# A change to a kernel

A Trainium2 kernel in Tile for eight cores. Each change is traced through the code before it is run; then its result is given, and at the end why.

## The inputs

From the reference program:

~~~python
D_MODEL = 1024
BATCH = 1
SEQ = 1024
DEPTH = 1
N_NSA_HEADS = 8
NSA_KV_GROUPS = 2
NSA_HEAD_DIM = 64
CMP_LEN = 32
CMP_STRIDE = 16
CMP_HIDDEN = 256
SLC_BLOCK = 64
SLC_TOP_N = 16
WINDOW = 512
N_MLA_HEADS = 8
MLA_NOPE_DIM = 64
MLA_ROPE_DIM = 32
MLA_V_DIM = 64
MLA_Q_LORA = 256
MLA_KV_LORA = 128
ROPE_THETA = 10000.0
MIX_WIDTH = N_NSA_HEADS * NSA_HEAD_DIM + N_MLA_HEADS * MLA_V_DIM
D_FF = -(-8 * D_MODEL // (3 * 256)) * 256
D_PLE = 256
QBLK = 128
ALPHA = (2 * DEPTH) ** 0.25
BETA = (8 * DEPTH) ** -0.25
LN_EPS = 1e-5
RMS_EPS = 1e-6
NEG_INF = -1e30
FORCE_SCORE = 1e6
NSA_KV_W = NSA_KV_GROUPS * NSA_HEAD_DIM
IN_SPLITS = (N_NSA_HEADS * NSA_HEAD_DIM, NSA_KV_W, NSA_KV_W, NSA_KV_W, NSA_KV_W, NSA_KV_W, NSA_KV_W,
             3 * N_NSA_HEADS, MLA_Q_LORA, MLA_KV_LORA, MLA_ROPE_DIM)
D_IN = sum(IN_SPLITS)
kernel_name = 'hybrid_nsa_mla_deepnorm_block'
_first_inputs = setup_float32
_narrow_inputs = setup_float32
~~~

The reference program's inputs, by name, type and shape, before any split over the cores:

~~~text
x: bfloat16 [1, 1024, 1024]
p: bfloat16 [1, 1, 1024, 256]
w_in: bfloat16 [1, 1024, 1720]
w_ck1: bfloat16 [1, 2048, 256]
w_ck2: bfloat16 [1, 256, 64]
pos_ck: bfloat16 [1, 32, 64]
w_cv1: bfloat16 [1, 2048, 256]
w_cv2: bfloat16 [1, 256, 64]
pos_cv: bfloat16 [1, 32, 64]
mla_q_norm: bfloat16 [1, 256]
w_uq: bfloat16 [1, 256, 768]
mla_kv_norm: bfloat16 [1, 128]
w_ukv: bfloat16 [1, 128, 1024]
w_out: bfloat16 [1, 1024, 1024]
ln1_g: bfloat16 [1, 1024]
ln1_b: bfloat16 [1, 1024]
w_up: bfloat16 [1, 1024, 5632]
w_down: bfloat16 [1, 2816, 1024]
ln2_g: bfloat16 [1, 1024]
ln2_b: bfloat16 [1, 1024]
w_ple_gate: bfloat16 [1, 1024, 1024]
w_ple: bfloat16 [1, 256, 1024]
ln3_g: bfloat16 [1, 1024]
ln3_b: bfloat16 [1, 1024]
~~~

## The kernel

This version passes the check below.

~~~python
import numpy as np
import ml_dtypes
import concourse.bass as bass
import concourse.tile as tile
from concourse import mybir
BF = mybir.dt.bfloat16
F32 = mybir.dt.float32
FH = mybir.dt.float16
AF = mybir.ActivationFunctionType
ALU = mybir.AluOpType
AX = mybir.AxisListType.X
GROUP = [list(range(8))]
ALPHA = 2.0 ** 0.25
NEG = -1e30
VN_F = 136
VM_F = 66
def input_shard_spec():
    rows = ("core_a", "core_b", "hbm")
    return {"x": (None, rows, None), "p": (None, None, rows, None)}
def _tables():
    bf = ml_dtypes.bfloat16
    T = 1024
    pos = np.arange(T, dtype=np.float32)
    inv = (np.float32(10000.0) ** (-np.arange(16, dtype=np.float32) / np.float32(16))).astype(np.float32)
    ang = pos[:, None] * inv[None, :]
    cos, sin = np.cos(ang), np.sin(ang)
    rope = np.concatenate([cos, cos, -sin, sin], axis=1).astype(np.float32)
    kpos = np.arange(T)
    kaug = np.zeros((2, 64, T), np.float32)
    for i in range(2):
        kaug[i, 0] = (kpos // 128) * 128
        kaug[i, 1] = kpos % 128
        kaug[i, 2] = 1
        kaug[i, 32 + i] = 1
    cend = np.arange(64) * 16 + 31
    caug = np.zeros((64, 64), np.float32)
    caug[0] = (cend // 128) * 128
    caug[1] = cend % 128
    caug[2] = 1
    caug[34] = 1
    qaug = np.zeros((8, 32, T), np.float32)
    for h in range(8):
        s = 2.0 ** -(h + 1)
        qaug[h, 0] = s
        qaug[h, 1] = s
        qaug[h, 2] = -s * (kpos // 128) * 128
    q = np.arange(128)
    causal_s = np.where(q[None, :] > q[:, None], NEG, 0.0)
    win_s = np.where(q[None, :] <= q[:, None], NEG, 0.0)
    tt = np.arange(T)
    cm = (cend[None, :] <= tt[:, None]) & (np.arange(64)[None, :] < 63)
    cmp_s = np.where(cm, 0.0, NEG).reshape(8, 128, 64).transpose(1, 0, 2).reshape(128, 512)
    cmp_t = np.where(cm.T, 0.0, NEG)
    hi = np.float32(np.asarray(ALPHA, np.float32).astype(bf))
    lo = np.float32(ALPHA) - hi
    sq = np.concatenate([causal_s, causal_s.T, win_s, win_s.T, cmp_s], axis=1)
    valid = (tt >= 31).astype(np.float32).reshape(8, 128).T
    return dict(
        idt=np.concatenate([np.eye(128), np.eye(128) * hi, np.eye(128) * lo], axis=1).astype(bf),
        rope=rope.astype(np.float16),
        kaug=kaug.astype(bf),
        caug=caug.astype(bf),
        qaug=qaug.reshape(8 * 32, T).astype(bf),
        sq=sq.astype(bf),
        cmpt=cmp_t.astype(bf),
        valid=np.ascontiguousarray(valid),
    )
def mix(tiles, pieces):
    n = 0
    for i, (scores, values) in enumerate(tiles):
        scores()
        upto = len(pieces) * (i + 1) // len(tiles)
        for f in pieces[n:upto]:
            f()
        n = upto
        if i:
            tiles[i - 1][1]()
    return [tiles[-1][1]]
def kernel(tc, ins, outs):
    nc = tc.nc
    tabs = {k: nc.inline_tensor(np.ascontiguousarray(v), name="tab_" + k) for k, v in _tables().items()}
    dep = mybir.DependencyInfo(mybir.DependencyClass.Sync, mybir.DependencyReason.DATA)
    def after(inst, other):
        tc.add_manual_dep(inst.ins, other.ins.name, dep, reason="order of loads")
    order = tc.manual_schedule(engines={mybir.EngineType.PE, mybir.EngineType.DVE, mybir.EngineType.Activation, mybir.EngineType.SP})
    order.__enter__()
    x = ins["x"][0]
    w_in = ins["w_in"][0].rearrange("(k p) n -> p k n", p=128)
    w_up = ins["w_up"][0].rearrange("(k p) n -> p k n", p=128)
    w_down = ins["w_down"][0].rearrange("(j p) n -> p j n", p=128)
    w_gate = ins["w_ple_gate"][0].rearrange("(k p) n -> p k n", p=128)
    w_ple = ins["w_ple"][0].rearrange("(k p) n -> p k n", p=128)
    keep = tc.alloc_tile_pool(name="keep", bufs=1)
    ones = keep.tile([128, 1], BF, name="ones")
    bigw = tc.alloc_tile_pool(name="bigw", bufs=1)
    ps = tc.alloc_tile_pool(name="ps", bufs=1, space=bass.MemoryType.PSUM)
    def bank(tag, dt=F32, shape=(128, 512)):
        return ps.tile(list(shape), dt, name=tag, tag=tag, bufs=2)
    xT = keep.tile([128, 8, 128], BF, name="xT")
    ident = keep.tile([128, 3, 128], BF, name="ident")
    MT = keep.tile([128, 8, 128], BF, name="MT")
    mhalf = keep.tile([128, 2], F32, name="mhalf")
    lnr = keep.tile([32, 128], BF, name="lnr")
    lnc = keep.tile([128, 32], F32, name="lnc")
    pr = keep.tile([128, 256], BF, name="pr")
    prT = keep.tile([128, 2, 128], BF, name="prT")
    nc.gpsimd.memset(mhalf[:], -0.5)
    wout = bigw.tile([128, 8, 1024], BF, name="wout", tag="wout")
    chunks = [(j, min(4, 22 - j)) for j in range(0, 22, 4)]
    wup = [bigw.tile([128, 8, 2, 512], BF, name="wup%d" % c, tag="wup%d" % c) for c in range(3)]
    att = tc.alloc_tile_pool(name="att", bufs=1)
    sq = att.tile([128, 512 + 512], BF, name="sq")
    masks = {n: sq[:, 128 * i:128 * (i + 1)] for i, n in enumerate(("cs", "ct", "ws", "wt"))}
    idm = ident[:, 0, :]
    cmps = sq[:, 512:1024].rearrange("p (b c) -> p b c", b=8)
    cmpt = att.tile([64, 1024], BF, name="cmpt")
    valid = att.tile([128, 8], F32, name="valid")
    N3 = att.tile([128, 3, 1024], BF, name="N3")
    C2 = att.tile([128, 2, 528], BF, name="C2")
    VN = att.tile([128, 8, VN_F], BF, name="VN")
    VM = att.tile([128, 8, VM_F], BF, name="VM")
    M2 = att.tile([128, 2, 1024], FH, name="M2")
    KC = att.tile([128, 64], BF, name="KC")
    VC = att.tile([64, 65], BF, name="VC")
    wc1 = att.tile([128, 2, 16, 256], BF, name="wc1")
    wc2 = att.tile([128, 2, 2, 64], BF, name="wc2")
    posr = att.tile([32, 2, 2, 64], BF, name="posr")
    idh = att.tile([128, 128], FH, name="idh")
    wk = tc.alloc_tile_pool(name="wk", bufs=1)
    Am = [wk.tile([128, 4, 128], FH, name="Am%d" % i) for i in range(2)]
    An = [wk.tile([128, 4, 128], BF, name="An%d" % i) for i in range(2)]
    gate = wk.tile([128, 8, 3], F32, name="gate")
    om = wk.tile([128, 8, 128], BF, name="om")
    SO = wk.tile([128, 8, 128], BF, name="SO")
    sel = wk.tile([128, 128], BF, name="sel")
    own = wk.tile([128, 1024], BF, name="own")
    R = wk.tile([128, 2, 2, 4], F32, name="R")
    okay = wk.tile([128, 16], BF, name="okay")
    low = wk.tile([1, 1], F32, name="low")
    flag = wk.tile([1, 1], mybir.dt.int32, name="flag")
    def score(qap, kap, hf, A, col, lo):
        parts = wk.tile([128, 4, 2], F32, name="parts", tag="parts", bufs=2)
        steps = []
        def piece(i, qb, cur, k):
            n = 128 * len(cur)
            s = bank("s")
            mm = []
            if lo and cur[0] == qb - 4:
                mm.append((0, "ws"))
            if cur[-1] == qb:
                mm.append((n - 128, "cs"))
            nc.tensor.matmul(s[:, 0:n], lhsT=qap(qb), rhs=kap(cur[0] * 128, n), start=True, stop=not mm)
            for jx, (o, m) in enumerate(mm):
                nc.tensor.matmul(s[:, o:o + 128], lhsT=idm, rhs=masks[m], start=False, stop=jx == len(mm) - 1)
            if hf:
                nc.vector.tensor_reduce(out=parts[:, i, k:k + 1], in_=s[:, 0:n], axis=AX, op=ALU.max)
            else:
                nc.vector.tensor_reduce(out=A[:, i, col:col + 1], in_=s[:, 0:n], axis=AX, op=ALU.max, negate=True)
        for i in range(4):
            qb = 4 * hf + i
            blocks = list(range(max(0, qb - 4) if lo else 0, qb + 1))
            h = min(4, (len(blocks) + 1) // 2) if hf else 4
            for k, cur in enumerate(c for c in (blocks[:h], blocks[h:]) if c):
                steps.append(lambda i=i, qb=qb, cur=cur, k=k: piece(i, qb, cur, k))
        if hf:
            steps.append(lambda: nc.vector.tensor_reduce(out=A[:, :, col], in_=parts[:], axis=AX, op=ALU.max, negate=True))
        return steps
    def put_max(A, dst, hf):
        dt = A[:].dtype
        p = bank("s", dt, (128, 4, 128))
        for i in range(4):
            nc.tensor.transpose(p[:, i, :], A[:, i, :], idh[:] if dt == FH else idm)
        nc.vector.tensor_copy(out=dst[96:128, 0, hf * 512:(hf + 1) * 512], in_=p[96:128, :, :].rearrange("p a b -> p (a b)"))
    def packs(hf, lo):
        if hf == 0:
            return [[[(0, 0, 4)], [(1, 1, 3), (3, 3, 1)]], [[(2, 2, 2)]]]
        if lo:
            return [[[(3, 4, 4)], [(4, 4, 4)]], [[(2, 4, 3), (0, 4, 1)], [(5, 5, 3), (7, 7, 1)]], [[(1, 4, 2), (6, 6, 2)]]]
        return [[[(0, 4, 4)], [(1, 4, 4)]], [[(2, 4, 4)], [(3, 4, 4)]], [[(4, 4, 4)], [(5, 5, 3), (7, 7, 1)]], [[(6, 6, 2)]]]
    def attend(qap, kap, vap, hf, lo, fin):
        hold = []
        out = []
        def scores(tiles, where):
            st = bank("st", F32, (128, 1024))
            pT = wk.tile([128, 1024], BF, name="pT", tag="pT", bufs=4)
            for bi, banks in enumerate(tiles):
                off = 512 * bi
                for kb, q0, n in banks:
                    mm = []
                    if q0 == kb:
                        mm.append((0, "ct"))
                    if lo and q0 <= kb + 4 < q0 + n:
                        mm.append(((kb + 4 - q0) * 128, "wt"))
                    nc.tensor.matmul(st[:, off:off + n * 128], lhsT=kap(kb * 128, 128), rhs=qap(q0 * 128, n * 128), start=True, stop=not mm)
                    for jx, (o, m) in enumerate(mm):
                        nc.tensor.matmul(st[:, off + o:off + o + 128], lhsT=idm, rhs=masks[m], start=False, stop=jx == len(mm) - 1)
                    for i in range(n):
                        where.append((kb, q0 + i, pT[:, off + i * 128:off + (i + 1) * 128]))
                    off += n * 128
            nc.scalar.activation(out=pT[:, 0:off], in_=st[:, 0:off], func=AF.Exp)
        def values(where, last):
            first = not hold
            if first:
                hold.append(bank("o", F32, (128, 4, 128)))
            o = hold[0]
            for jx, (kb, q, p) in enumerate(where):
                nc.tensor.matmul(o[:, q - 4 * hf, 0:65], lhsT=p, rhs=vap(kb), start=first and jx == 0, stop=last and jx == len(where) - 1)
            if last:
                fin(o)
        all_ = packs(hf, lo)
        for ti, tiles in enumerate(all_):
            where = []
            out.append((lambda tiles=tiles, where=where: scores(tiles, where),
                        lambda where=where, ti=ti: values(where, ti == len(all_) - 1)))
        return out
    def scale_out(o, hf, g, dst):
        r = wk.tile([128, 4], F32, name="r", tag="r", bufs=4)
        inv = R[:, hf, g - 1, :] if g else r[:]
        nc.vector.reciprocal(out=inv, in_=o[:, :, 64])
        if g is not None:
            nc.vector.tensor_tensor(out=r[:], in0=inv, in1=gate[:, 4 * hf:4 * hf + 4, g], op=ALU.mult)
        nc.vector.tensor_tensor(out=dst, in0=o[:, :, 0:64], in1=r[:].unsqueeze(2).to_broadcast([128, 4, 64]), op=ALU.mult)
    def own_scores(hf):
        h = slice(hf * 512, (hf + 1) * 512)
        for i in range(2):
            nc.vector.tensor_tensor(out=own[64 * i:64 * i + 64, h], in0=N3[0:64, 0, h], in1=N3[0:64, 1 + i, h], op=ALU.mult)
    def shift_rows(hf, stand_in, exact):
        s = bank("s")
        h = slice(hf * 512, (hf + 1) * 512)
        if stand_in:
            nc.tensor.matmul(s[:], lhsT=sel[:], rhs=own[:, h], start=True, stop=not exact)
        if exact:
            for i in range(4):
                nc.tensor.matmul(s[:, i * 128:(i + 1) * 128], lhsT=An[hf][:, i, :], rhs=idm, start=i == 0 and not stand_in, stop=i == 3)
        nc.vector.tensor_copy(out=N3[96:128, 0, h], in_=s[96:128, :])
    def check():
        nc.vector.tensor_scalar(out=okay[:], in0=R[:].rearrange("p a b c -> p (a b c)"), scalar1=1e-30, scalar2=None, op0=ALU.is_ge)
        s = bank("s")
        nc.tensor.matmul(s[0:1, 0:16], lhsT=ones[:], rhs=okay[:], start=True, stop=True)
        nc.vector.tensor_reduce(out=low[:], in_=s[0:1, 0:16], axis=AX, op=ALU.min)
        nc.vector.tensor_scalar(out=flag[:], in0=low[:], scalar1=127.5, scalar2=None, op0=ALU.is_lt)
    def s_mla(hf):
        return score(lambda qb: M2[:, 0, qb * 128:(qb + 1) * 128], lambda c, n: M2[:, 1, c:c + n], hf, Am[hf], 96, False)
    def t_mla(hf):
        return attend(lambda c, n: M2[:, 0, c:c + n], lambda c, n: M2[:, 1, c:c + n], lambda kb: VM[:, kb, 0:65], hf, False,
                      lambda o: scale_out(o, hf, None, om[:, 4 * hf:4 * hf + 4, 64:128]))
    qb_ = lambda qb: N3[:, 0, qb * 128:(qb + 1) * 128]
    def s_slc(hf):
        return score(qb_, lambda c, n: N3[:, 1, c:c + n], hf, An[hf], 96, False)
    def s_win(hf):
        return score(qb_, lambda c, n: N3[:, 2, c:c + n], hf, An[hf], 97, True)
    def s_cmp(hf):
        s = bank("s")
        for i in range(4):
            qb = 4 * hf + i
            nc.tensor.matmul(s[:, i * 64:(i + 1) * 64], lhsT=qb_(qb), rhs=KC[:], start=True, stop=False)
            nc.tensor.matmul(s[:, i * 64:(i + 1) * 64], lhsT=idm, rhs=cmps[:, qb, :], start=False, stop=True)
        nc.vector.tensor_reduce(out=An[hf][:, :, 98], in_=s[:, 0:256].rearrange("p (a b) -> p a b", a=4), axis=AX, op=ALU.max, negate=True)
    qt = lambda c, n: N3[:, 0, c:c + n]
    ot = [[wk.tile([128, 4, 64], F32, name="ot%d%d" % (hf, i)) for i in range(3)] for hf in range(2)]
    def t_slc(hf):
        return attend(qt, lambda c, n: N3[:, 1, c:c + n], lambda kb: VN[:, kb, 0:65], hf, False,
                      lambda o: scale_out(o, hf, 1, ot[hf][1][:]))
    def t_cmp(hf):
        hold = []
        def scores():
            st = bank("st", F32, (128, 1024))
            nc.tensor.matmul(st[0:64, 0:512], lhsT=KC[:], rhs=qt(hf * 512, 512), start=True, stop=False)
            nc.tensor.matmul(st[0:64, 0:512], lhsT=idm[0:64, 0:64], rhs=cmpt[:, hf * 512:(hf + 1) * 512], start=False, stop=True)
            pT = wk.tile([64, 512], BF, name="pTc", tag="pTc", bufs=2)
            hold.append(pT)
            nc.scalar.activation(out=pT[:], in_=st[0:64, 0:512], func=AF.Exp)
        def values():
            o = bank("o", F32, (128, 4, 128))
            for i in range(4):
                nc.tensor.matmul(o[:, i, 0:65], lhsT=hold[0][:, i * 128:(i + 1) * 128], rhs=VC[:], start=True, stop=True)
            scale_out(o, hf, 0, ot[hf][0][:])
            combine(hf)
        return [(scores, values)]
    def t_win(hf):
        def fin(o):
            scale_out(o, hf, 2, ot[hf][2][:])
            nc.gpsimd.tensor_tensor(out=ot[hf][2][:], in0=ot[hf][1][:], in1=ot[hf][2][:], op=ALU.add)
        return attend(qt, lambda c, n: N3[:, 2, c:c + n], lambda kb: VN[:, kb, 65:130], hf, True, fin)
    def combine(hf):
        nc.vector.tensor_tensor(out=om[:, 4 * hf:4 * hf + 4, 0:64], in0=ot[hf][0][:], in1=ot[hf][2][:], op=ALU.add)
    def flip(hf):
        p = bank("s", BF, (128, 4, 128))
        for i in range(4):
            nc.tensor.transpose(p[:, i, :], om[:, 4 * hf + i, :], idm)
        nc.scalar.copy(out=SO[:, 4 * hf:4 * hf + 4, :], in_=p[:])
    def compress():
        hb = wk.tile([128, 4, 1], F32, name="hb")
        u = wk.tile([128, 4, 64], F32, name="u")
        w = wk.tile([128, 4, 64], F32, name="w")
        hT = wk.tile([128, 4, 64], BF, name="hT")
        hold = []
        def part(kv, half):
            if not hold:
                hold.append(bank("o"))
                nc.tensor.matmul(hold[0][:, 0:260], lhsT=idm, rhs=zero[:], start=True, stop=False)
            ph = hold[0]
            c0 = (kv * 2 + half) * 65
            for l in range(16):
                c = l if l < 8 else l + 8
                e = c0 + (l >= 8)
                nc.tensor.matmul(ph[:, e:e + 64], lhsT=wc1[:, kv, l, half * 128:(half + 1) * 128], rhs=C2[:, kv, c:c + 8 * 63 + 1:8],
                                 start=False, stop=kv + half == 2 and l == 15)
        def gelu():
            h4 = hold[0][:, 0:260].rearrange("p (a b) -> p a b", a=4)
            nc.vector.tensor_reduce(out=hb[:], in_=h4[:, :, 0::64], axis=AX, op=ALU.add)
            nc.vector.tensor_tensor(out=u[:], in0=h4[:, :, 1:65], in1=hb[:].to_broadcast([128, 4, 64]), op=ALU.add)
            nc.gpsimd.tensor_tensor(out=w[:], in0=u[:], in1=u[:], op=ALU.mult)
            nc.gpsimd.tensor_scalar(out=w[:], in0=w[:], scalar1=0.044715, scalar2=1.0, op0=ALU.mult, op1=ALU.add)
            nc.gpsimd.tensor_tensor(out=w[:], in0=w[:], in1=u[:], op=ALU.mult)
            nc.scalar.activation(out=w[:], in_=w[:], func=AF.Tanh, scale=0.7978845608028654)
            nc.gpsimd.tensor_scalar(out=w[:], in0=w[:], scalar1=0.5, scalar2=0.5, op0=ALU.mult, op1=ALU.add)
            nc.gpsimd.tensor_tensor(out=hT[:], in0=w[:], in1=u[:], op=ALU.mult)
        def out():
            pkv = bank("o")
            for half in range(2):
                nc.tensor.matmul(pkv[0:64, 0:64], lhsT=wc2[:, 0, half, :], rhs=hT[:, half, :], start=half == 0, stop=half == 1)
            for half in range(2):
                nc.tensor.matmul(pkv[0:64, 64:128], lhsT=hT[:, 2 + half, :], rhs=wc2[:, 1, half, :], start=half == 0, stop=half == 1)
            nc.vector.tensor_copy(out=KC[0:64, :], in_=pkv[0:64, 0:64])
            nc.vector.tensor_copy(out=VC[:, 0:64], in_=pkv[0:64, 64:128])
            nc.vector.memset(VC[:, 64:65], 1.0)
        return [lambda kv=kv, half=half: part(kv, half) for kv in range(2) for half in range(2)] + [gelu], [out]
    def gates():
        nc.scalar.activation(out=gate[:], in_=VN[:, :, 130:133], func=AF.Tanh, scale=0.5)
        nc.vector.tensor_scalar(out=gate[:], in0=gate[:], scalar1=0.5, scalar2=0.5, op0=ALU.mult, op1=ALU.add)
        nc.vector.tensor_tensor(out=gate[:, :, 0], in0=gate[:, :, 0], in1=valid[:], op=ALU.mult)
    pj = tc.alloc_tile_pool(name="pj", bufs=1, side="right")
    xr = pj.tile([128, 1024], BF, name="xr")
    rope = pj.tile([128, 64], FH, name="rope")
    win = pj.tile([128, 8, 1720], BF, name="win")
    wuq = pj.tile([128, 2, 768], BF, name="wuq")
    wukv = pj.tile([128, 1024], BF, name="wukv")
    gb = pj.tile([3, 128], BF, name="gb")
    gf = pj.tile([128, 3], F32, name="gf")
    idle = pj.tile([128, 512], BF, name="idle")
    def warm(n, rhs):
        d = bank("s")
        for i in range(n):
            nc.tensor.matmul(d[:], lhsT=rhs[:, 0:128] if len(rhs.shape) == 2 else ident[:, 0, :], rhs=rhs, start=True, stop=True)
    flight = []
    def load(out, in_, first=None, depth=3):
        d = nc.sync.dma_start(out=out, in_=in_)
        if first is not None:
            after(d, first)
        if len(flight) >= depth:
            after(d, flight[-depth])
        flight.append(d)
    pid_s = nc.sync.partition_id()
    nc.sync.dma_start(out=xr[:], in_=x)
    nc.scalar.dma_start(out=ident[:].rearrange("p a b -> p (a b)"), in_=tabs["idt"][:, :])
    nc.sync.dma_start(out=win[:, 0:4, 1304:1720], in_=w_in[:, 0:4, 1304:1720])
    nc.sync.dma_start(out=win[:, 4:8, 1304:1720], in_=w_in[:, 4:8, 1304:1720])
    nc.scalar.dma_start(out=gb[0:2, :], in_=ins["mla_q_norm"][0].rearrange("(k p) -> k p", p=128))
    nc.scalar.dma_start(out=gb[2:3, :], in_=ins["mla_kv_norm"][0:1, :])
    nc.scalar.dma_start(out=wukv[:], in_=ins["w_ukv"][0])
    nc.sync.dma_start(out=wuq[:], in_=ins["w_uq"][0].rearrange("(k p) n -> p k n", p=128))
    nc.sync.dma_start(out=rope[:], in_=tabs["rope"][bass.ds(pid_s * 128, 128), :])
    for c0, c1_ in ((512, 896), (896, 1304)):
        for k in (0, 4):
            load(win[:, k:k + 4, c0:c1_], w_in[:, k:k + 4, c0:c1_])
    for k in (0, 4):
        load(win[:, k:k + 4, 0:512], w_in[:, k:k + 4, 0:512])
    load(sq[:], tabs["sq"][:, :])
    load(N3[64:128, 1:3, :], tabs["kaug"].rearrange("a p t -> p a t"))
    nc.sync.dma_start(out=N3[64:96, 0, :], in_=tabs["qaug"][bass.ds(pid_s * 32, 32), :])
    for i, n in enumerate(("pos_ck", "pos_cv")):
        nc.sync.dma_start(out=posr[:, i, :, :], in_=ins[n][0].unsqueeze(1).to_broadcast([32, 2, 64]))
    nc.sync.dma_start(out=KC[64:128, :], in_=tabs["caug"][:, :])
    nc.sync.dma_start(out=valid[:], in_=tabs["valid"][:, :])
    nc.sync.dma_start(out=wc2[:, 0, :, :], in_=ins["w_ck2"][0].rearrange("(l p) n -> p l n", p=128))
    nc.sync.dma_start(out=wc2[:, 1, :, :], in_=ins["w_cv2"][0].rearrange("(l p) n -> p l n", p=128))
    load(cmpt[:], tabs["cmpt"][:, :])
    for i, n in enumerate(("ln1_g", "ln1_b", "ln2_g", "ln2_b")):
        nc.sync.dma_start(out=lnr[8 * i:8 * i + 8, :], in_=ins[n][0].rearrange("(k p) -> k p", p=128))
    nc.sync.dma_start(out=pr[:], in_=ins["p"][0, 0])
    SN = pj.tile([64, 8, 3, 128], BF, name="SN")
    SC = pj.tile([128, 8, 2, 64], BF, name="SC")
    SVN = pj.tile([128, 8, VN_F], BF, name="SVN")
    SVM = pj.tile([128, 8, VM_F], BF, name="SVM")
    SM = pj.tile([96, 8, 2, 128], FH, name="SM")
    nc.vector.memset(idle[:], 0.0)
    nc.vector.memset(ones[:], 1.0)
    nc.gpsimd.memset(SVM[:], 1.0)
    nc.gpsimd.memset(SVN[:], 1.0)
    nc.gpsimd.memset(M2[96:128, :, :], 0.0)
    nc.gpsimd.memset(M2[96:97, 1, :], 1.0)
    nc.gpsimd.memset(N3[96:128, 0, :], 0.0)
    zero = wk.tile([128, 260], BF, name="zero")
    nc.vector.memset(sel[:], 0.0)
    nc.vector.memset(sel[0:64, 96:97], -1.0)
    nc.vector.memset(sel[64:128, 97:98], -1.0)
    for t in Am + An + [zero]:
        nc.gpsimd.memset(t[:], 0.0)
    warm(5, idle[:])
    nc.vector.tensor_copy(out=idh[:], in_=idm)
    pt = bank("s", BF, (128, 8, 128))
    for k in range(8):
        nc.tensor.transpose(pt[:, k, :], xr[:, k * 128:(k + 1) * 128], idm)
    nc.vector.tensor_copy(out=xT[:, 0:4, :], in_=pt[:, 0:4, :])
    nc.vector.tensor_copy(out=xT[:, 4:8, :], in_=pt[:, 4:8, :])
    warm(5, idle[:])
    def featT(dst, cols):
        for k in range(8):
            nc.tensor.matmul(dst, lhsT=win[:, k, cols:cols + 128], rhs=xT[:, k, :], start=(k == 0), stop=(k == 7))
    def tok(dst, c0, n):
        for k in range(8):
            nc.tensor.matmul(dst, lhsT=xT[:, k, :], rhs=win[:, k, c0:c0 + n], start=(k == 0), stop=(k == 7))
    def positions():
        pp = bank("o", BF, (128, 2, 32))
        for i in range(2):
            nc.tensor.transpose(pp[:, i, :], posr[:, i, :, :].rearrange("p a b -> p (a b)"), idm[0:32, 0:32])
        for d in range(2):
            for c in range(2):
                nc.vector.tensor_copy(out=C2[64 * d:64 * d + 64, :, 520 * c:520 * c + 8], in_=pp[64 * d:64 * d + 64, :, 16 * c + d:16 * c + 16:2])
    pg_ = bank("o", BF, (128, 1024))
    nc.tensor.transpose(pg_[:, 0:3], gb[:], idm[0:3, 0:3])
    nc.vector.tensor_copy(out=gf[:], in_=pg_[:, 0:3])
    latT = pj.tile([128, 3, 128], FH, name="latT")
    sqT = pj.tile([128, 3, 128], BF, name="sqT")
    rs = pj.tile([128, 2], F32, name="rs")
    rstd = pj.tile([128, 2], F32, name="rstd")
    rq = pj.tile([128, 1], F32, name="rq")
    qs = pj.tile([128, 9, 96], FH, name="qs")
    ks_ = pj.tile([128, 8, 96], FH, name="ks_")
    def latents(dst, i0, n):
        for i in range(n):
            featT(dst[:, i, :], 1304 + 128 * (i0 + i))
        nc.scalar.activation(out=sqT[:, i0:i0 + n, :], in_=dst[:, 0:n, :], func=AF.Square)
        for i in range(n):
            nc.vector.tensor_scalar(out=latT[:, i0 + i, :], in0=dst[:, i, :], scalar1=gf[:, i0 + i:i0 + i + 1], scalar2=None, op0=ALU.mult)
    def scale_of(c, i0, n):
        for i in range(n):
            nc.tensor.matmul(pk[:, 64 + c:65 + c], lhsT=sqT[:, i0 + i, :], rhs=ones[:], start=(i == 0), stop=(i == n - 1))
        nc.vector.tensor_scalar(out=rs[:, c:c + 1], in0=pk[:, 64 + c:65 + c], scalar1=1.0 / (128 * n), scalar2=1e-6, op0=ALU.mult, op1=ALU.add)
        nc.gpsimd.tensor_tensor(out=rstd[:, c:c + 1], in0=rs[:, c:c + 1], in1=mhalf[:, 0:1], op=ALU.pow)
    plk = bank("o", F32, (128, 4, 128))
    plq = bank("o", F32, (128, 4, 128))
    pk = bank("s")
    pv = bank("st", F32, (128, 1024))
    pq = bank("st", F32, (128, 1024))
    latents(plk, 2, 1)
    tok(pk[:, 0:32], 1688, 32)
    nc.vector.tensor_copy(out=qs[:, 8, 64:96], in_=pk[:, 0:32])
    latents(plq, 0, 2)
    scale_of(1, 2, 1)
    for i in range(2):
        nc.tensor.matmul(pv[:, i * 512:(i + 1) * 512], lhsT=latT[:, 2, :], rhs=wukv[:, i * 512:(i + 1) * 512], start=True, stop=True)
    scale_of(0, 0, 2)
    for i in range(2):
        nc.tensor.matmul(pq[:, 0:512], lhsT=latT[:, i, :], rhs=wuq[:, i, 0:512], start=(i == 0), stop=(i == 1))
    for i in range(2):
        nc.tensor.matmul(pq[:, 512:768], lhsT=latT[:, i, :], rhs=wuq[:, i, 512:768], start=(i == 0), stop=(i == 1))
    pv3 = pv[:].rearrange("p (h d) -> p h d", h=8)
    pq3 = pq[:, 0:768].rearrange("p (h d) -> p h d", h=8)
    nc.vector.tensor_scalar(out=ks_[:, :, 0:64], in0=pv3[:, :, 0:64], scalar1=rstd[:, 1:2], scalar2=None, op0=ALU.mult)
    nc.vector.tensor_scalar(out=rq[:], in0=rstd[:, 0:1], scalar1=96.0 ** -0.5, scalar2=None, op0=ALU.mult)
    nc.scalar.activation(out=qs[:, 0:8, 64:96], in_=pq3[:, :, 64:96], func=AF.Copy, scale=rq[:, 0:1])
    nc.scalar.activation(out=qs[:, 0:8, 0:64], in_=pq3[:, :, 0:64], func=AF.Copy, scale=rq[:, 0:1])
    nc.scalar.activation(out=SVM[:, :, 0:64], in_=pv3[:, :, 64:128], func=AF.Copy, scale=rstd[:, 1:2])
    ra = pj.tile([128, 9, 32], FH, name="ra")
    rb = pj.tile([128, 9, 32], FH, name="rb")
    bc = lambda ap, n: ap.unsqueeze(1).to_broadcast([128, 9, n])
    nc.vector.tensor_tensor(out=ra[:], in0=qs[:, :, 64:96], in1=bc(rope[:, 0:32], 32), op=ALU.mult)
    nc.vector.tensor_tensor(out=rb[:, :, 0:16], in0=qs[:, :, 80:96], in1=bc(rope[:, 32:48], 16), op=ALU.mult)
    nc.vector.tensor_tensor(out=rb[:, :, 16:32], in0=qs[:, :, 64:80], in1=bc(rope[:, 48:64], 16), op=ALU.mult)
    nc.vector.tensor_tensor(out=qs[:, :, 64:96], in0=ra[:], in1=rb[:], op=ALU.add)
    nc.vector.tensor_copy(out=ks_[:, :, 64:96], in_=qs[:, 8, 64:96].unsqueeze(1).to_broadcast([128, 8, 32]))
    pca = bank("o", F32, (128, 4, 128))
    pcb = bank("o", F32, (128, 4, 128))
    featT(pca[:, 0, :], 512)
    featT(pcb[:, 0, :], 640)
    tq = bank("s", FH, (128, 8, 128))
    tk = [bank("st", FH, (128, 2048)), bank("s", FH, (128, 1024))]
    for h in range(8):
        nc.tensor.transpose(tq[0:96, h, :], qs[:, h, :], idh[:])
    for h in range(8):
        nc.tensor.transpose(tk[h // 4][0:96, (h % 4) * 128:(h % 4 + 1) * 128], ks_[:, h, :], idh[:])
    nc.vector.tensor_copy(out=SM[:, :, 0, :], in_=tq[0:96, :, :])
    smdone = nc.scalar.copy(out=SM[:, 0:4, 1, :], in_=tk[0][0:96, 0:512].rearrange("p (h t) -> p h t", h=4))
    nc.vector.tensor_copy(out=SM[:, 4:8, 1, :], in_=tk[1][0:96, 0:512].rearrange("p (h t) -> p h t", h=4))
    featT(pca[:, 1, :], 768)
    cctx = tc.collective(replica_groups=GROUP, shared_outs=[N3[0:64], C2[:, :, 8:520], VN[:], VM[:], M2[0:96]], sems=5)
    cc = cctx.__enter__()
    sm = cc.sems
    i0 = cc.remote_dma_broadcast_einops(M2[0:96, :, :].rearrange("p s (r t) -> p s r t", r=8), SM[:], remote_sem=sm[0], rearrange="R p S s t -> S p s R t")
    i1 = cc.remote_dma_broadcast_einops(VM[:], SVM[:], remote_sem=sm[1], rearrange="R p S f -> S p R f")
    cc.wait_inc(sm[0], i0, acquire=[M2[0:96]])
    cc.wait_inc(sm[1], i1, acquire=[VM[:]])
    def load_wc1(pieces, first):
        for i, half in pieces:
            l = slice(8 * half, 8 * half + 8)
            load(wc1[:, i, l, :], ins[("w_ck1", "w_cv1")[i]][0].rearrange("(l p) n -> p l n", p=128)[:, l, :], first, depth=2)
    load_wc1([(0, 0)], smdone)
    featT(pcb[:, 1, :], 1024)
    cT = pj.tile([128, 2, 2, 64], BF, name="cT")
    kT = pj.tile([128, 2, 128], BF, name="kT")
    tV = pj.tile([128, 280], BF, name="tV")
    nc.scalar.copy(out=cT[:, 0, :, :], in_=pca[:, 0, :].rearrange("p (t e) -> p e t", e=2))
    nc.vector.tensor_copy(out=cT[:, 1, :, :], in_=pcb[:, 0, :].rearrange("p (t e) -> p e t", e=2))
    nc.scalar.copy(out=kT[:, 0, :], in_=pca[:, 1, :])
    for g in range(2):
        for par in range(2):
            nc.vector.tensor_copy(out=SC[64 * par:64 * par + 64, 4 * g:4 * g + 4, :, :],
                                  in_=cT[64 * g:64 * g + 64, :, par, :].unsqueeze(1).to_broadcast([64, 4, 2, 64]))
    pt3 = bank("s")
    tok(pt3[:, 0:152], 1152, 152)
    tok(pt3[:, 152:280], 896, 128)
    nc.vector.tensor_copy(out=kT[:, 1, :], in_=pcb[:, 1, :])
    nc.scalar.copy(out=tV[:], in_=pt3[:, 0:280])
    for g in range(2):
        nc.vector.tensor_copy(out=SN[:, 4 * g:4 * g + 4, 1:3, :], in_=kT[64 * g:64 * g + 64, :, :].unsqueeze(1).to_broadcast([64, 4, 2, 128]))
    m1, m0 = s_mla(1), s_mla(0)
    pqn = [bank("o", F32, (128, 4, 128)), bank("s", F32, (128, 4, 128))]
    for i in range(4):
        featT(pqn[i // 2][:, i % 2, :], 128 * i)
    nc.scalar.activation(out=SN[:, 0:4:2, 0, :], in_=pqn[0][0:64, 0:2, :], func=AF.Copy, scale=0.125)
    nc.scalar.activation(out=SN[:, 1:4:2, 0, :], in_=pqn[0][64:128, 0:2, :], func=AF.Copy, scale=0.125)
    nc.vector.tensor_scalar(out=SN[:, 4::2, 0, :], in0=pqn[1][0:64, 0:2, :], scalar1=0.125, scalar2=None, op0=ALU.mult)
    sndone = nc.vector.tensor_scalar(out=SN[:, 5::2, 0, :], in0=pqn[1][64:128, 0:2, :], scalar1=0.125, scalar2=None, op0=ALU.mult)
    for g in range(2):
        nc.vector.tensor_copy(out=SVN[:, 4 * g:4 * g + 4, 0:64], in_=tV[:, 152 + 64 * g:216 + 64 * g].unsqueeze(1).to_broadcast([128, 4, 64]))
        nc.vector.tensor_copy(out=SVN[:, 4 * g:4 * g + 4, 65:129], in_=tV[:, 64 * g:64 + 64 * g].unsqueeze(1).to_broadcast([128, 4, 64]))
    nc.vector.tensor_copy(out=SVN[:, :, 130:133], in_=tV[:, 128:152].rearrange("p (h c) -> p h c", c=3))
    i3 = cc.remote_dma_broadcast_einops(N3[0:64, :, :].rearrange("p s (r t) -> p s r t", r=8), SN[:], remote_sem=sm[3], rearrange="R p S s t -> S p s R t")
    i4 = cc.remote_dma_broadcast_einops(VN[:], SVN[:], remote_sem=sm[4], rearrange="R p S f -> S p R f")
    i2 = cc.remote_dma_broadcast_einops(C2[:, :, 8:520].rearrange("p s (r t) -> p s r t", r=8), SC[:], remote_sem=sm[2], rearrange="R p S s t -> S p s R t")
    cc.wait_inc(sm[3], i3, acquire=[N3[0:64]])
    cc.wait_inc(sm[4], i4, acquire=[VN[:]])
    cc.wait_inc(sm[2], i2, acquire=[C2[:, :, 8:520]])
    cctx.__exit__(None, None, None)
    pj.release()
    load_wc1([(0, 1), (1, 0), (1, 1)], sndone)
    late = tc.alloc_tile_pool(name="late", bufs=1, side="right")
    wup += [late.tile([128, 8, 2, 512], BF, name="wup%d" % c) for c in range(3, 6)]
    wo = ins["w_out"][0]
    for g in range(2):
        for half in range(2):
            r = 512 * g + 256 * half
            load(wout[64 * g:64 * g + 64, 4 * half:4 * half + 4, :], wo[r:r + 256, :].rearrange("(h p) n -> p h n", p=64))
    def load_up(c, first=None):
        j, n = chunks[c]
        for g in range(2):
            b = 2816 * g + j * 128
            for k in range(0, 8, 4):
                load(wup[c][:, k:k + 4, g, 0:n * 128], w_up[:, k:k + 4, b:b + n * 128], first)
    for c in range(4):
        load_up(c)
    c1, c2 = compress()
    pm = lambda A, dst, hf: [lambda: put_max(A[hf], dst, hf)]
    pm = lambda A, dst, hf: [lambda: put_max(A[hf], dst, hf)]
    nil = lambda t: [(lambda: None, t[0])]
    for f in m1[:8] + [lambda: own_scores(1), lambda: shift_rows(1, True, False), positions, gates]:
        f()
    tail = mix(t_slc(1), m1[8:] + [lambda: own_scores(0), lambda: shift_rows(0, True, False)] + m0 + pm(Am, M2, 1))
    tail = mix(nil(tail) + t_win(1), pm(Am, M2, 0) + c1[:3])
    tail = mix(nil(tail) + t_mla(1), c1[3:])
    tail = mix(nil(tail) + t_slc(0) + t_win(0), c2 + [lambda: s_cmp(1), lambda: s_cmp(0)])
    tail = mix(nil(tail) + t_mla(0), [lambda: shift_rows(1, True, True), lambda: shift_rows(0, True, True), check])
    tail = mix(nil(tail) + t_cmp(1) + t_cmp(0), [])
    tail[0]()
    redo = nc.values_load(flag[0:1, 0:1], min_val=0, max_val=1)
    def exact_rows(hf):
        nc.vector.memset(N3[96:128, 0, hf * 512:(hf + 1) * 512], 0.0)
        for f in s_slc(hf) + s_win(hf):
            f()
        shift_rows(hf, False, True)
    with tc.If(redo != 0, preferred_fallthrough_block=False):
        for hf in range(2):
            exact_rows(hf)
            mix(t_slc(hf) + t_win(hf), [])[0]()
            combine(hf)
    flip(1)
    flip(0)
    plc = bank("o", BF, (128, 1024))
    nc.tensor.transpose(plc[:, 0:32], lnr[:], idm[0:32, 0:32])
    for k in range(2):
        nc.tensor.transpose(plc[:, 128 * (k + 1):128 * (k + 2)], pr[:, k * 128:(k + 1) * 128], idm)
    plcopy = nc.vector.tensor_copy(out=lnc[:], in_=plc[:, 0:32])
    nc.vector.tensor_scalar(out=prT[:], in0=plc[:, 128:384].rearrange("p (a b) -> p a b", a=2), scalar1=0.5, scalar2=None, op0=ALU.mult)
    def residual(acc, src):
        for n in range(2):
            for k in range(4):
                for a in (1, 2):
                    nc.tensor.matmul(acc[n][:, k * 128:(k + 1) * 128], lhsT=src[:, 4 * n + k, :], rhs=ident[:, a, :], start=k == 0 and a == 1, stop=False)
    with tc.collective(replica_groups=GROUP, shared_outs=[MT[:]], sems=1) as cc:
        inc = cc.remote_dma_broadcast_einops(MT[:], SO[:], remote_sem=cc.sems[0], rearrange="R p S t -> S p R t")
        load_up(4, plcopy)
        load_up(5)
        acc = [bank("st", F32, (128, 1024)) for n in range(2)]
        residual(acc, xT)
        warm(12, SO[:, 4:8, :])
        cc.wait_inc(cc.sems[0], inc, acquire=[MT[:]])
    wk.release()
    att.release()
    ff = tc.alloc_tile_pool(name="ff", bufs=1, reuse_waits="tile")
    wdown = ff.tile([128, 22, 1024], BF, name="wdown")
    wple = ff.tile([128, 2, 1024], BF, name="wple")
    g3 = ff.tile([128, 1024], BF, name="g3")
    b3 = ff.tile([128, 1024], BF, name="b3")
    nc.sync.dma_start(out=wple[:], in_=w_ple)
    for j in range(0, 22, 4):
        n = min(4, 22 - j)
        nc.sync.dma_start(out=wdown[:, j:j + n, :], in_=w_down[:, j:j + n, :])
    nc.sync.dma_start(out=g3[:], in_=ins["ln3_g"][0:1, :].to_broadcast([128, 1024]))
    nc.sync.dma_start(out=b3[:], in_=ins["ln3_b"][0:1, :].to_broadcast([128, 1024]))
    def normed(r, out):
        st = ff.tile([128, 2, 6], F32, name="st6", tag="st6", bufs=2)
        mv = ff.tile([128, 2], F32, name="mv", tag="mv", bufs=2)
        ve = ff.tile([128, 2], F32, name="ve", tag="ve", bufs=2)
        for i in range(2):
            nc.vector.bn_stats(out=st[:, i, :], in_=r[i][:, 0:512])
        nc.vector.bn_aggr(out=mv[:], in_=st[:].rearrange("p a b -> p (a b)"))
        nc.vector.tensor_scalar(out=ve[:, 0:1], in0=mv[:, 1:2], scalar1=1e-5, scalar2=None, op0=ALU.add)
        nc.gpsimd.tensor_tensor(out=ve[:, 0:1], in0=ve[:, 0:1], in1=mhalf[:, 0:1], op=ALU.pow)
        nc.vector.scalar_tensor_tensor(out=ve[:, 1:2], in0=mv[:, 0:1], scalar=-1.0, in1=ve[:, 0:1], op0=ALU.mult, op1=ALU.mult)
        nc.scalar.activation(out=out[:, 512:1024], in_=r[1][:, 0:512], func=AF.Identity, scale=ve[:, 0:1], bias=ve[:, 1:2])
        nc.vector.tensor_scalar(out=out[:, 0:512], in0=r[0][:, 0:512], scalar1=ve[:, 0:1], scalar2=ve[:, 1:2], op0=ALU.mult, op1=ALU.add)
    def transposed(src, c, name):
        dst = ff.tile([128, 8, 128], BF, name=name)
        pa = bank("s", BF, (128, 8, 128))
        pb = bank("s", BF, (128, 8, 128))
        for k in range(8):
            nc.tensor.transpose((pa if k % 2 else pb)[:, k, :], src[:, k * 128:(k + 1) * 128], ident[:, 0, :])
        for k in range(8):
            if k % 2:
                nc.vector.tensor_scalar(out=dst[:, k, :], in0=pa[:, k, :], scalar1=lnc[:, c + k:c + k + 1], scalar2=lnc[:, c + 8 + k:c + 9 + k], op0=ALU.mult, op1=ALU.add)
            else:
                nc.scalar.activation(out=dst[:, k, :], in_=pb[:, k, :], func=AF.Identity, scale=lnc[:, c + k:c + k + 1], bias=lnc[:, c + 8 + k:c + 9 + k])
        return dst
    for n in range(2):
        for k in range(8):
            nc.tensor.matmul(acc[n][:, 0:512], lhsT=MT[:, k, :], rhs=wout[:, k, n * 512:(n + 1) * 512], start=False, stop=k == 7)
    wgate = bigw.tile([128, 8, 1024], BF, name="wgate", tag="wout")
    for k in range(0, 8, 4):
        nc.sync.dma_start(out=wgate[:, k:k + 4, :], in_=w_gate[:, k:k + 4, :])
    xh1 = ff.tile([128, 1024], BF, name="xh1")
    normed(acc, xh1)
    x1T = transposed(xh1, 0, "x1T")
    ple = ff.tile([128, 1024], F32, name="ple")
    def ple_half(dst, start, stop):
        for n in range(2):
            for k in range(2):
                nc.tensor.matmul(dst[n][:, 0:512], lhsT=prT[:, k, :], rhs=wple[:, k, n * 512:(n + 1) * 512], start=start and k == 0, stop=stop and k == 1)
    hT = ff.tile([128, 22, 128], BF, name="hTf")
    for ci, (j0, n) in enumerate(chunks):
        pg = bank("s", F32, (128, 4, 128))
        pu = bank("o", F32, (128, 4, 128))
        for dst, g in ((pg, 0), (pu, 1)):
            for i in range(n):
                for k in range(8):
                    nc.tensor.matmul(dst[:, i, :], lhsT=wup[ci][:, k, g, i * 128:(i + 1) * 128], rhs=x1T[:, k, :], start=k == 0, stop=k == 7)
        th = ff.tile([128, 4, 128], F32, name="th", tag="th", bufs=2)
        nc.scalar.activation(out=th[:, 0:n, :], in_=pg[:, 0:n, :], func=AF.Tanh, scale=0.5)
        nc.vector.scalar_tensor_tensor(out=th[:, 0:n, :], in0=th[:, 0:n, :], scalar=1.0, in1=pg[:, 0:n, :], op0=ALU.add, op1=ALU.mult)
        nc.vector.scalar_tensor_tensor(out=hT[:, j0:j0 + n, :], in0=th[:, 0:n, :], scalar=0.5, in1=pu[:, 0:n, :], op0=ALU.mult, op1=ALU.mult)
    pp = [bank("o") for n in range(2)]
    ple_half(pp, True, True)
    for n in range(2):
        nc.scalar.activation(out=ple[:, n * 512:(n + 1) * 512], in_=pp[n][:], func=AF.Copy)
    acc = [bank("st", F32, (128, 1024)) for n in range(2)]
    residual(acc, x1T)
    for n in range(2):
        for j in range(22):
            nc.tensor.matmul(acc[n][:, 0:512], lhsT=hT[:, j, :], rhs=wdown[:, j, n * 512:(n + 1) * 512], start=False, stop=j == 21)
    xh2 = ff.tile([128, 1024], BF, name="xh2")
    normed(acc, xh2)
    x2T = transposed(xh2, 16, "x2T")
    base = [bank("st", F32, (128, 1024)) for n in range(2)]
    sg = ff.tile([128, 1024], F32, name="sg")
    r3 = [ff.tile([128, 512], F32, name="r3%d" % n) for n in range(2)]
    gt = [bank("o") for n in range(2)]
    for n in range(2):
        h = slice(n * 512, (n + 1) * 512)
        for k in range(8):
            nc.tensor.matmul(gt[n][:], lhsT=x2T[:, k, :], rhs=wgate[:, k, h], start=k == 0, stop=k == 7)
        if n == 0:
            residual(base, x2T)
            ple_half(base, False, True)
    for n in range(2):
        h = slice(n * 512, (n + 1) * 512)
        nc.scalar.activation(out=sg[:, h], in_=gt[n][:], func=AF.Tanh, scale=0.5)
        nc.vector.tensor_tensor(out=sg[:, h], in0=sg[:, h], in1=ple[:, h], op=ALU.mult)
        nc.vector.tensor_tensor(out=r3[n][:], in0=sg[:, h], in1=base[n][:, 0:512], op=ALU.add)
    y = ff.tile([128, 1024], BF, name="y")
    normed(r3, y)
    for n in range(2):
        h = slice(n * 512, (n + 1) * 512)
        nc.vector.tensor_tensor(out=y[:, h], in0=y[:, h], in1=g3[:, h], op=ALU.mult)
        nc.vector.tensor_tensor(out=y[:, h], in0=y[:, h], in1=b3[:, h], op=ALU.add)
    Y = bigw.tile([128, 8, 1024], BF, name="Y", tag="wup0")
    with tc.collective(replica_groups=GROUP, shared_outs=[Y[:]], sems=1) as cc:
        inc = cc.remote_dma_broadcast_einops(Y[:], y[:], remote_sem=cc.sems[0], repeat="R p f -> S p R f")
        cc.wait_inc(cc.sems[0], inc, acquire=[Y[:]])
    nc.sync.dma_start(out=outs[0][0].rearrange("(r p) f -> p r f", p=128), in_=Y[:])
    order.__exit__(None, None, None)
    ff.release()
    late.release()
    ps.release()
    bigw.release()
    keep.release()
~~~

## The check

Each version is built for the chip and then run in the instruction-level simulator with its race detector on. The run must end, and the outputs must be finite and agree with the reference within bounds. A version can fail by a data race, a semaphore race, a deadlock, NaN or inf, wrong values, a read of memory that it has not written, or a refusal by the build. The simulator fills memory that was never written with NaN and refuses most reads of bytes that still belong to an earlier tile. Tile gives a tile its slot at its first write; tiles of one tag take their slots in the order in which the code first writes them, while other ready work may be reordered; a deadlock over slots is found when the kernel is built.

## Change 1, to the kernel above

~~~diff
--- before.py
+++ after.py
@@ -232,7 +232,7 @@
         if exact:
             for i in range(4):
                 nc.tensor.matmul(s[:, i * 128:(i + 1) * 128], lhsT=An[hf][:, i, :], rhs=idm, start=i == 0 and not stand_in, stop=i == 3)
-        nc.vector.tensor_copy(out=N3[96:128, 0, h], in_=s[96:128, :])
+        nc.scalar.copy(out=N3[96:128, 0, h], in_=s[96:128, :])
     def check():
         nc.vector.tensor_scalar(out=okay[:], in0=R[:].rearrange("p a b c -> p (a b c)"), scalar1=1e-30, scalar2=None, op0=ALU.is_ge)
         s = bank("s")
@@ -288,7 +288,7 @@
         p = bank("s", BF, (128, 4, 128))
         for i in range(4):
             nc.tensor.transpose(p[:, i, :], om[:, 4 * hf + i, :], idm)
-        nc.scalar.copy(out=SO[:, 4 * hf:4 * hf + 4, :], in_=p[:])
+        return nc.scalar.copy(out=SO[:, 4 * hf:4 * hf + 4, :], in_=p[:])
     def compress():
         hb = wk.tile([128, 4, 1], F32, name="hb")
         u = wk.tile([128, 4, 64], F32, name="u")
@@ -549,34 +549,28 @@
             b = 2816 * g + j * 128
             for k in range(0, 8, 4):
                 load(wup[c][:, k:k + 4, g, 0:n * 128], w_up[:, k:k + 4, b:b + n * 128], first)
-    for c in range(4):
+    for c in range(3):
         load_up(c)
     c1, c2 = compress()
     pm = lambda A, dst, hf: [lambda: put_max(A[hf], dst, hf)]
     pm = lambda A, dst, hf: [lambda: put_max(A[hf], dst, hf)]
     nil = lambda t: [(lambda: None, t[0])]
-    for f in m1[:8] + [lambda: own_scores(1), lambda: shift_rows(1, True, False), positions, gates]:
+    for f in m1[:4] + [lambda: own_scores(1), lambda: shift_rows(1, True, False), positions, gates]:
         f()
-    tail = mix(t_slc(1), m1[8:] + [lambda: own_scores(0), lambda: shift_rows(0, True, False)] + m0 + pm(Am, M2, 1))
+    tail = mix(t_slc(1), m1[4:] + [lambda: own_scores(0), lambda: shift_rows(0, True, False)] + m0 + pm(Am, M2, 1))
     tail = mix(nil(tail) + t_win(1), pm(Am, M2, 0) + c1[:3])
     tail = mix(nil(tail) + t_mla(1), c1[3:])
     tail = mix(nil(tail) + t_slc(0) + t_win(0), c2 + [lambda: s_cmp(1), lambda: s_cmp(0)])
     tail = mix(nil(tail) + t_mla(0), [lambda: shift_rows(1, True, True), lambda: shift_rows(0, True, True), check])
     tail = mix(nil(tail) + t_cmp(1) + t_cmp(0), [])
     tail[0]()
-    redo = nc.values_load(flag[0:1, 0:1], min_val=0, max_val=1)
     def exact_rows(hf):
         nc.vector.memset(N3[96:128, 0, hf * 512:(hf + 1) * 512], 0.0)
         for f in s_slc(hf) + s_win(hf):
             f()
         shift_rows(hf, False, True)
-    with tc.If(redo != 0, preferred_fallthrough_block=False):
-        for hf in range(2):
-            exact_rows(hf)
-            mix(t_slc(hf) + t_win(hf), [])[0]()
-            combine(hf)
     flip(1)
-    flip(0)
+    sent = flip(0)
     plc = bank("o", BF, (128, 1024))
     nc.tensor.transpose(plc[:, 0:32], lnr[:], idm[0:32, 0:32])
     for k in range(2):
@@ -588,13 +582,19 @@
             for k in range(4):
                 for a in (1, 2):
                     nc.tensor.matmul(acc[n][:, k * 128:(k + 1) * 128], lhsT=src[:, 4 * n + k, :], rhs=ident[:, a, :], start=k == 0 and a == 1, stop=False)
+    acc = [bank("st", F32, (128, 1024)) for n in range(2)]
+    residual(acc, xT)
+    redo = nc.values_load(flag[0:1, 0:1], min_val=0, max_val=1)
+    with tc.If(redo != 0):
+        for hf in range(2):
+            exact_rows(hf)
+            mix(t_slc(hf) + t_win(hf), [])[0]()
+            combine(hf)
+            flip(hf)
     with tc.collective(replica_groups=GROUP, shared_outs=[MT[:]], sems=1) as cc:
         inc = cc.remote_dma_broadcast_einops(MT[:], SO[:], remote_sem=cc.sems[0], rearrange="R p S t -> S p R t")
-        load_up(4, plcopy)
-        load_up(5)
-        acc = [bank("st", F32, (128, 1024)) for n in range(2)]
-        residual(acc, xT)
-        warm(12, SO[:, 4:8, :])
+        for c in range(3, 6):
+            load_up(c, sent)
         cc.wait_inc(cc.sems[0], inc, acquire=[MT[:]])
     wk.release()
     att.release()
@@ -604,9 +604,10 @@
     g3 = ff.tile([128, 1024], BF, name="g3")
     b3 = ff.tile([128, 1024], BF, name="b3")
     nc.sync.dma_start(out=wple[:], in_=w_ple)
-    for j in range(0, 22, 4):
-        n = min(4, 22 - j)
-        nc.sync.dma_start(out=wdown[:, j:j + n, :], in_=w_down[:, j:j + n, :])
+    for h in range(2):
+        for j in range(0, 22, 8):
+            n = min(8, 22 - j)
+            nc.sync.dma_start(out=wdown[:, j:j + n, 512 * h:512 * h + 512], in_=w_down[:, j:j + n, 512 * h:512 * h + 512])
     nc.sync.dma_start(out=g3[:], in_=ins["ln3_g"][0:1, :].to_broadcast([128, 1024]))
     nc.sync.dma_start(out=b3[:], in_=ins["ln3_b"][0:1, :].to_broadcast([128, 1024]))
     def normed(r, out):
~~~

### Trace

1. The hunks, in order.
 - `shift_rows`: the evacuation of `s[96:128, :]` into `N3[96:128, 0, h]` goes from Vector to Scalar.
 - `flip` now returns its `nc.scalar.copy` into `SO`.
 - Prefetch: `load_up(c)` early for c = 0..2 instead of 0..3.
 - Score pieces: `m1[:4]` runs first, and `m1[4:]` goes into the first `mix`.
 - `redo` and the `tc.If` leave their place before the flips. `sent = flip(0)` is kept.
 - `acc` (two tiles of tag `st`) and `residual(acc, xT)` now stand before `values_load` and the `tc.If`. The If body also calls `flip(hf)`.
 - In the MT collective, `load_up(c, sent)` for c = 3..5 replaces the former loads, and `warm(12, ...)` is gone.
 - `wdown` is loaded in column halves, by blocks of 8 rows of j.

2. Is the Scalar copy in `shift_rows` legal? The source is fp32 PSUM at partitions 96 to 127, the destination is bf16 SBUF on the same partitions, 512 elements wide. Scalar reads PSUM and writes SBUF. The later readers are the matmuls through `qt` and `qb_`, on tracked tiles, so Tile adds the semaphores. In `exact_rows` a Vector memset of the same bytes precedes it, and the dependency tracking covers that write after write too. This closes.

3. Does `m1[:4]` lose a piece? For hf = 1 and lo False, qb = 4..7 has 5, 6, 7 and 8 blocks, and h is 3, 3, 4, 4. Each gives two pieces, so there are 8 steps, and one final reduce makes 9. `m1[:4]` covers i = 0 and 1; `m1[4:]` holds four pieces and the reduce.
 `pm(Am, M2, 1)` is last in the piece list of that `mix`, after the reduce has written `Am[1][:, :, 96]`. In `mix`, `upto` reaches `len(pieces)` at the last tile, so all pieces run. `parts` has two buffers; m1's tile is created at the `s_mla(1)` call and m0's at `s_mla(0)`, so the two are distinct. This is sound.

4. Do the weight loads still cover their tiles? Early c = 0..2 and later 3..5 make six chunks; `wup[3]` to `wup[5]` are the tiles in `late`. Chunk 5 has j = 20, n = 2, columns 0 to 255, and its matmuls read only `i < 2`.
 `wdown`: j = 0, 8, 16 with n = 8, 8, 6 gives 22 rows, and h = 0, 1 gives columns 0 to 511 and 512 to 1023. Everything read by `wdown[:, j, n * 512:(n + 1) * 512]` is written.
 `after(d, sent)` points from a load to an earlier Scalar copy, outside the If. No backward edge comes from it.

5. What is lost with `warm(12, SO[:, 4:8, :])`? It wrote a scratch `s` bank that nobody read. Its removal takes no wait that other instructions need. `plcopy` keeps its place and merely goes unused.

6. Is `SO` right when the If is taken? The flips before it write `SO` from the first `om`. Inside, `combine(hf)` rewrites `om[:, 4*hf:4*hf+4, 0:64]`, and `flip(hf)` rewrites the same half of `SO` from `om`, whose columns 64 to 127 still hold the MLA result. `ot[hf][0]` is kept from `t_cmp`. The broadcast follows the If in the code and reads `SO`. The values would be right.

7. PSUM by tag. `bank` uses `bufs=2` for each tag. `s` is 2 KiB per partition, so 2 banks; `o` likewise has 2 banks; `st` with (128, 1024) fp32 is 4 KiB, 2 banks per slot, 4 banks in all. The total is 2 + 2 + 4 = 8, which the Trainium skill's PSUM page gives as all the banks of a partition. There is no spare bank, and no third `st` slot.

8. Who holds the `st` slots when the If is entered? Before the new lines, the last `st` tiles are those of `t_cmp(1)` and `t_cmp(0)`. Each is read by its Exp activation and can then be released. Next comes `acc = [bank("st", F32, (128, 1024)) for n in range(2)]`.
 `residual(acc, xT)` writes them: for n = 0, 4 values of k times 2 identity parts give 8 matmuls into `acc[0][:, 0:512]`, and n = 1 gives 8 into `acc[1]`. Both tiles are thus first written and both slots are taken. All these matmuls have `stop=False`.

9. When are these slots freed? A tile is released after all its accessors. Those of `acc[0]` and `acc[1]` include `nc.tensor.matmul(acc[n][:, 0:512], lhsT=MT[:, k, :], rhs=wout[...], start=False, stop=k == 7)`, then `normed(acc, xh1)` with its `bn_stats` and the Scalar and Vector reads. All stand after the If and after the collective that fills `MT`. Nothing reads or closes `acc` before the If.

10. Does the If body need an `st` slot? For hf = 0, `exact_rows(0)` uses only `s` tiles: score pieces and `shift_rows`. Then `mix(t_slc(0) + t_win(0), [])` calls the first `scores`, which runs `st = bank("st", F32, (128, 1024))` and writes it by `nc.tensor.matmul(st[:, off:off + n * 128], ...)`.
 `packs(0, ...)` has two tile groups, so `t_slc(0)` and `t_win(0)` make four `st` tiles. For hf = 1, slc has 4 groups and win 3, so seven more. The first of the eleven is the third live tile on a tag of two slots.

11. Could that first write be delayed past the readers of `acc`? The If is scheduled as one unit whose instructions do not mix with those outside, and PE is also under `manual_schedule`. The first `st` write in the body must wait for the release of `acc[0]`. That release needs the `MT` matmuls, which are behind the If on PE, and `MT` needs the broadcast of `SO`, which the If's own `flip` writes. The cycle is: If body, release of `acc[0]`, `MT` matmul and `normed`, If body.

12. Does it matter that `redo` is normally 0? Slots are given while the kernel is built, and the body is traced whatever the flag holds. The unmodified order had `acc` created after the If, when the body's `st` tiles were already read by their Exp. The moved lines remove exactly that, so the cycle exists on every schedule.

13. Ranking. Steps 2 to 6 closed. The finding of steps 8 to 12 is certain and is met while the slots are assigned, before any value is computed. The forecast is a deadlock over the two `st` slots: both are held by the open `acc` tiles across an If whose body asks for more.

Verdict before the run: it deadlocks (chance of passing: 4 in 100).

### Result

The version deadlocked.

~~~text
concourse.bass_interp.DeadlockException: Deadlock detected!
Tile st_1067 (needed by I-1025, BassTileConditionalBlock from kernel.py::588) is waiting for a slot of tag 'st' (without tag= or offset=, a tile's tag is its name) of pool 'ps' (bufs=2); all of that tag's slots are held by st_993, st_994.
If the tiles on a line above must be live at the same time, raise bufs= for their tag or give some of them another tag.
Core 0, ins I-1319, InstRemoteDMABroadcastHostgenTriggerAnt from kernel.py::595 deadlocked waiting for instruction I-1316, InstTensorCopy from kernel.py::291 to complete in instruction I-1319
Core 0, ins I-1319, InstRemoteDMABroadcastHostgenTriggerAnt from kernel.py::595 deadlocked waiting for instruction I-1132, InstTensorCopy from kernel.py::291 to complete in instruction I-1319
Core 0, ins I-1320, InstDMACopy from kernel.py::348 deadlocked waiting for instruction I-1025, BassTileConditionalBlock from kernel.py::588 to start in instruction I-1320
Core 0, ins I-1321, InstDMACopy from kernel.py::348 deadlocked waiting for instruction I-1320, InstDMACopy from kernel.py::348 to start in instruction I-1321
Core 0, ins I-1322, InstDMACopy from kernel.py::348 deadlocked waiting for instruction I-1321, InstDMACopy from kernel.py::348 to start in instruction I-1322
Core 0, ins I-1325, InstDMACopy from kernels/tile_own_531a790e55
~~~

## Trying a fix

Steps 8 to 12 found this fault: st_993 and st_994 are the two acc tiles, held across conditional block I-1025, whose body asks for st_1067. With PSUM full, acc and residual(acc, xT) must follow the If; the collective gives both released slots and work during the exchange.

~~~diff
--- before.py
+++ after.py
@@ -583,6 +583,4 @@
                 for a in (1, 2):
                     nc.tensor.matmul(acc[n][:, k * 128:(k + 1) * 128], lhsT=src[:, 4 * n + k, :], rhs=ident[:, a, :], start=k == 0 and a == 1, stop=False)
-    acc = [bank("st", F32, (128, 1024)) for n in range(2)]
-    residual(acc, xT)
     redo = nc.values_load(flag[0:1, 0:1], min_val=0, max_val=1)
     with tc.If(redo != 0):
@@ -596,4 +594,6 @@
         for c in range(3, 6):
             load_up(c, sent)
+        acc = [bank("st", F32, (128, 1024)) for n in range(2)]
+        residual(acc, xT)
         cc.wait_inc(cc.sems[0], inc, acquire=[MT[:]])
     wk.release()
~~~

The eleven st tiles of the If body all reach their Exp before acc is first written, so two slots suffice and PSUM stays at eight banks. The later MT matmuls still accumulate onto the residual. The flips inside the If, the Scalar copy in shift_rows and the late weight loads could hide a second fault, but steps 2 to 6 hold on recount, so the remaining risk is small. Chance of passing: 88 in 100.

The patched version passed the check.

The run confirms that the slot deadlock is gone and that the check finds no second fault; the If body's flips and the other hunks were not tested alone, and the patched version was not run on a chip. The patch cures the fault. It gives up the early `residual`. "must follow the If" is too strong: the pass shows only that this placement cures the fault.

## Why change 1 failed

The deciding rule comes from the message and the code: a conditional block is ordered as one unit, so tiles that stay open across it take slots from all that its body requests. Two things protected these lines before the change: `acc` was created after the If, and each score tile is released after its Exp, so two `st` slots served every request.

On a chip. The build stops while the instructions are being ordered, so no program exists and nothing reaches a chip.

The trace in hindsight. The forecast was right. Steps 8 to 11 decided it and hold. The message bears out step 11 on ordering the If as one unit, and the stop while instructions were being ordered bears out step 12, that the value of `redo` does not matter. The pass of the patched version, with `acc` created after the If again, agrees with both. Step 6, on the values of a taken branch, is not settled by the message, nor by a pass that does not show which way the branch went.

To carry over. When a tile is first written ahead of a conditional block and is still used after it, its slot is taken for the whole block. Check what the body requests of that tag against the slots that are left, even if the branch is rarely taken. With both `st` slots free, as in the patched version, tiles that the body releases as it goes can share them.
